# A change to a kernel

A Trainium2 kernel in Tile. Each change is traced through the code before it is run; then its result is given, and at the end why.

## The inputs

From the reference program:

~~~python
D_MODEL = 2048
BATCH = 1
SEQ = 256
DEPTH = 2
CHUNK = 64
Q_BLOCK = 128
HEAD_DIM = 128
N_HEADS = D_MODEL // HEAD_DIM
SB_HEADS = N_HEADS // 2
DIFF_HEADS = N_HEADS - SB_HEADS
SB_DIM = HEAD_DIM
DIFF_QK_DIM = HEAD_DIM // 2
DIFF_V_DIM = HEAD_DIM
ROT_DIM = DIFF_QK_DIM // 4
ROPE_THETA = 500000.0
SB_WIDTH = SB_HEADS * SB_DIM
DIFF_QK_WIDTH = DIFF_HEADS * 2 * DIFF_QK_DIM
DIFF_V_WIDTH = DIFF_HEADS * DIFF_V_DIM
MIX_WIDTH = SB_WIDTH + DIFF_V_WIDTH
IN_WIDTH = 3 * SB_WIDTH + 2 * DIFF_QK_WIDTH + DIFF_V_WIDTH
D_FF = (-(-8 * D_MODEL // 3) + 255) // 256 * 256
EPS = 1e-6
kernel_name = "stickbreak_diffattn_hybrid_encoder"
_drawn_inputs = setup_inputs
def setup_inputs(seed: int = 0) -> dict:
    key = jax.random.key(seed)
    ks = jax.random.split(key, 16)
    f32 = jnp.float32
    def nrm(k, shape, fan_in):
        return jax.random.normal(k, shape, f32) * (fan_in ** -0.5)
    def gain(k, shape):
        return 1.0 + 0.02 * jax.random.normal(k, shape, f32)
    return {
        "x": jax.random.normal(ks[0], (BATCH, SEQ, D_MODEL), f32),
        "w_in": nrm(ks[1], (DEPTH, D_MODEL, IN_WIDTH), D_MODEL),
        "w_o": nrm(ks[2], (DEPTH, MIX_WIDTH, D_MODEL), MIX_WIDTH),
        "sb_out_norm": gain(ks[3], (DEPTH, SB_HEADS, SB_DIM)),
        "diff_subln": gain(ks[4], (DEPTH, DIFF_HEADS, DIFF_V_DIM)),
        "lambda_q1": 0.1 * jax.random.normal(ks[5], (DEPTH, DIFF_QK_DIM), f32),
        "lambda_k1": 0.1 * jax.random.normal(ks[6], (DEPTH, DIFF_QK_DIM), f32),
        "lambda_q2": 0.1 * jax.random.normal(ks[7], (DEPTH, DIFF_QK_DIM), f32),
        "lambda_k2": 0.1 * jax.random.normal(ks[8], (DEPTH, DIFF_QK_DIM), f32),
        "pre_mix_norm": gain(ks[9], (DEPTH, D_MODEL)),
        "post_mix_norm": gain(ks[10], (DEPTH, D_MODEL)),
        "pre_ffn_norm": gain(ks[11], (DEPTH, D_MODEL)),
        "post_ffn_norm": gain(ks[12], (DEPTH, D_MODEL)),
        "w_gate": nrm(ks[13], (DEPTH, D_MODEL, D_FF), D_MODEL),
        "w_up": nrm(ks[14], (DEPTH, D_MODEL, D_FF), D_MODEL),
        "w_down": nrm(ks[15], (DEPTH, D_FF, D_MODEL), D_FF),
    }
def setup_inputs(seed=0):
    import zlib
    import numpy as np
    out = dict(_drawn_inputs(seed))
    spreads = {}
    factors = {'sb_out_norm': 3.381, 'diff_subln': 4.005, 'post_ffn_norm': 3.664}
    for name, (base, spread) in spreads.items():
        noise = np.random.default_rng([zlib.crc32(name.encode()), seed]).standard_normal(out[name].shape)
        drawn = base * np.exp(spread * noise) if base else spread * noise
        out[name] = __import__('jax').numpy.asarray(drawn.astype(out[name].dtype))
    for name, factor in factors.items():
        out[name] = (out[name] * factor).astype(out[name].dtype)
    return out
~~~

## The kernel

This version passes the check below. Parts that the changes do not touch are left out, as marked.

~~~python
import math
from contextlib import ExitStack
import concourse.bass as bass
import concourse.tile as tile
from concourse import mybir
from concourse._compat import with_exitstack
from concourse.masks import make_identity
F32 = mybir.dt.float32
F32R = mybir.dt.float32r
BF16 = mybir.dt.bfloat16
AF = mybir.ActivationFunctionType
ALU = mybir.AluOpType
AX = mybir.AxisListType
PSUM = bass.MemoryType.PSUM
P = 128
D = 2048
S = 256
L = 2
NT = S // P
KT = D // P
NH = 8
FF = 5632
CW = 512
EPS = 1e-6
NEG = -1e30
LOOKAHEAD = 4
PACE = 2
DEFER = 8
DEFER_ACT = 5
URGENT = 50
TAIL = 3
KP_O = (4, 5, 6, 7, 0, 1, 2, 3)
SEVEN = (2, 4, 6)
FIRST_SEVEN = (4, 6)
FIRST_ORDER = (0, 1, 3, 2, 4, 5, 6, 7)
OPENING = (
    ("x", 0, 0), ("w", 1, 0), ("x", 0, 1), ("mm", 0, 0), ("w", 2, 0), ("x", 1, 0), ("mm", 1, 0), ("mm", 0, 1),
    ("w", 3, 0), ("x", 1, 1), ("mm", 1, 1), ("mm", 2, 0), ("w", 4, 0), ("x", 0, 2), ("mm", 2, 1), ("mm", 3, 0),
    ("w", 5, 0), ("x", 1, 2), ("mm", 3, 1), ("x", 0, 3), ("w", 6, 0), ("x", 1, 3),
)
def lambda_init(layer):
    return 0.8 - 0.6 * math.exp(-0.3 * layer)
@with_exitstack
def kernel_body(
# ... lines 45 to 64 left out
):
    nc = tc.nc
    const = ctx.enter_context(tc.tile_pool(name="const", bufs=1))
    small = ctx.enter_context(tc.tile_pool(name="small", bufs=4))
    wpool = ctx.enter_context(tc.tile_pool(name="wpool", bufs=1))
    ps = ctx.enter_context(tc.tile_pool(name="ps", bufs=1, space=PSUM))
    def acc_bank(name):
        return ps.tile([P, CW], F32, tag="acc", bufs=4, name=name)
    def bank(name):
        return ps.tile([P, CW], F32, tag="b", bufs=3, name=name)
    def last_bank(name):
        return ps.tile([P, CW], F32, tag="o", bufs=1, name=name)
    def four_banks(odd, names):
        makers = (bank, bank, bank, last_bank) if odd else (acc_bank,) * 4
        return [make(n) for make, n in zip(makers, names)]
    stream = []
    def queue_pair(w2d, kp, c):
        stream.append(
            w2d[kp * 2 * P : (kp + 1) * 2 * P, c * CW : (c + 1) * CW].rearrange("(k p) n -> p k n", p=P)
        )
        return len(stream) - 1
    plan = []
    sevens = set()
    for l in range(L):
        lay = {"in": {}, "o": {}, "gate": {}, "up": {}, "down": {}}
# ... lines 90 to 101 left out
        for c, kp in order_o:
            lay["o"][c, kp] = queue_pair(w_o[l], kp, c)
        for c in range(FF // CW):
            for kp in FIRST_ORDER if c == 0 else range(KT // 2):
                lay["gate"][c, kp] = queue_pair(w_gate[l], kp, c)
                lay["up"][c, kp] = queue_pair(w_up[l], kp, c)
                if kp in (FIRST_SEVEN if c == 0 else SEVEN):
                    sevens.add(lay["up"][c, kp])
        for half in range(2):
            for kp in range(FF // P // 2):
                for c in (2 * half, 2 * half + 1):
                    lay["down"][c, kp] = queue_pair(w_down[l], kp, c)
        plan.append(lay)
    ready = {}
    raws, loads = [], []
    fed = [0]
    def fetch(upto):
        while len(raws) < min(upto, len(stream)):
            i = len(raws)
            raw = wpool.tile([P, 2, CW], F32, tag="raw", bufs=4, name=f"raw{i}")
            loads.append(nc.sync.dma_start(raw, stream[i]))
            raws.append(raw)
    mix_pool = [None]
    def mixed_weights(i):
        g, u = raws[i - 1], raws[i]
        sums = [mix_pool[0].tile([P, 2, CW], F32, tag="T", bufs=2, name=f"T{i}_{j}") for j in range(2)]
        t1, t3, t2, t4 = sums[0][:, 0, :], sums[0][:, 1, :], sums[1][:, 0, :], sums[1][:, 1, :]
# ... lines 129 to 131 left out
        hi = wpool.tile([P, 2, CW], F32R, tag="hi", bufs=6, name=f"hi{i}")
        lo = wpool.tile([P, 2, CW], F32R, tag="lo", bufs=6, name=f"lo{i}")
# ... lines 134 to 136 left out
        for j in range(2):
            th = mix_pool[0].tile([P, 2, CW], F32R, tag="Th", bufs=3, name=f"Th{i}_{j}")
            nc.scalar.activation(th, sums[j], AF.Copy)
            tl = mix_pool[0].tile([P, 2, CW], F32R, tag="Tl", bufs=3, name=f"Tl{i}_{j}")
            nc.vector.tensor_tensor(out=tl, in0=sums[j], in1=th.bitcast(F32), op=ALU.subtract)
            parts += [(th[:, k, :], tl[:, k, :]) for k in range(2)]
        b22, t1, t3, t2, t4 = parts
        return {"b22": b22, "t1": t1, "t2": t2, "t3": t3, "t4": t4}
    def feed(upto):
        fetch(upto)
        while fed[0] < min(upto, len(stream)):
# ... lines 148 to 153 left out
            hi = wpool.tile([P, 2, CW], F32R, tag="hi", bufs=6, name=f"hi{i}")
            nc.scalar.activation(hi, raw, AF.Copy)
            lo = wpool.tile([P, 2, CW], F32R, tag="lo", bufs=6, name=f"lo{i}")
# ... lines 157 to 159 left out
    def in_turn():
        return tc.issue_after(loads[-1].ins)
    def weights(i, ahead):
        feed(i + 1 + ahead)
        return ready[i]
    def exp_ln_tables():
        tc.keep_in_program_order(nc.scalar.preload_act_table_set("natural_log_exp_and_others"))
# ... lines 167 to 170 left out
    for t in range(NT):
        xt = const.tile([P, D], F32, name=f"x{t}")
        xs.append(xt)
    def load_x(t, h):
        cols = slice(h * D // 2, (h + 1) * D // 2)
        nc.sync.dma_start(xs[t][:, cols], xv[t][:, cols])
    rows0 = const.tile([32, P], F32, name="rows0")
    rows = const.tile([64, P], F32, name="rows")
    nc.sync.dma_start(rows0, pre_mix_norm.rearrange("l (k p) -> (l k) p", p=P))
    load_x(0, 0)
    fetch(1)
# ... lines 182 to 187 left out
    rope_sb = const.tile([P, NT, 32], F32, name="rope_sb")
    nc.sync.dma_start(rope_sb, rope.rearrange("(t p) c -> p t c", p=P))
    ident = const.tile([P, P], F32, name="ident")
    make_identity(nc, ident)
    gains = const.tile([P, 96], F32, name="gains")
    def gain_columns(src, a):
        n = src.shape[0]
        tb = bank(f"gains_ps{a}")
        nc.tensor.transpose(tb[:, 0:n], src, ident[0:n, 0:n])
        nc.vector.tensor_copy(gains[:, a : a + n], tb[:, 0:n])
    gain_columns(rows0, 0)
    lams = const.tile([P, 4, L * 64], F32, name="lams")
    negones = const.tile([P, P], F32, name="negones")
    negone = const.tile([P, P], F32R, name="negone")
    negtri = const.tile([P, P], F32R, name="negtri")
    ident16 = const.tile([P, P], BF16, name="ident16")
    hidden = const.tile([P, P], BF16, name="hidden")
    lamsign = const.tile([P, L, 4], F32, name="lamsign")
    def late_constants():
        nc.sync.dma_start(rows[0:32, :], pre_ffn_norm.rearrange("l (k p) -> (l k) p", p=P))
        nc.sync.dma_start(rows[32:48, :], sb_out_norm.rearrange("l h p -> (l h) p"))
        nc.sync.dma_start(rows[48:64, :], diff_subln.rearrange("l h p -> (l h) p"))
        for i, v in enumerate((lambda_q1, lambda_k1, lambda_q2, lambda_k2)):
            nc.sync.dma_start(lams[:, i, :], v.rearrange("l d -> (l d)").partition_broadcast(P))
        nc.gpsimd.memset(negones, -1.0)
        nc.vector.tensor_copy(negone, negones)
        nc.gpsimd.affine_select(
            out=negones, in_=negones, compare_op=ALU.is_ge, fill=0.0, base=0, pattern=[[-1, P]], channel_multiplier=1
        )
        nc.vector.tensor_copy(negtri, negones)
        nc.vector.tensor_copy(ident16, ident)
        nc.gpsimd.memset(hidden, NEG)
        nc.gpsimd.affine_select(
            out=hidden, in_=hidden, compare_op=ALU.is_ge, fill=0.0, base=0, pattern=[[-1, P]], channel_multiplier=1
        )
        gain_columns(rows, 32)
        nc.gpsimd.memset(lamsign, 1.0)
        lprod = const.tile([P, 2, L * 64], F32, name="lprod")
        lsum = const.tile([P, 2, L], F32, name="lsum")
        for i in range(2):
            nc.vector.tensor_tensor(out=lprod[:, i, :], in0=lams[:, 2 * i, :], in1=lams[:, 2 * i + 1, :], op=ALU.mult)
            nc.vector.tensor_reduce(
                out=lsum[:, i, :], in_=lprod[:, i, :].rearrange("p (l d) -> p l d", l=L), axis=AX.X, op=ALU.add
            )
        nc.scalar.activation(lsum, lsum, AF.Exp)
        for l in range(L):
            c0 = 80 + l * NH
            nc.vector.tensor_scalar_mul(gains[:, c0 : c0 + NH], gains[:, c0 : c0 + NH], 1.0 - lambda_init(l))
            for q in range(2):
                col = lamsign[:, l, 2 * q + 1 : 2 * q + 2]
                nc.vector.tensor_tensor(out=col, in0=lsum[:, 1, l : l + 1], in1=lsum[:, 0, l : l + 1], op=ALU.subtract)
                nc.vector.tensor_scalar_add(col, col, -lambda_init(l))
    eps = const.tile([P, 1], F32, name="eps")
    nc.gpsimd.memset(eps, EPS)
    def rsqrt(dst, src, inv, nm):
        n = dst.shape[-1]
        m = small.tile([P, 2, 4], F32, tag="rsq", bufs=4, name=f"rsq_{nm}")
        u, ms = m[:, 0, 0:n], m[:, 1, 0:n]
        nc.scalar.activation(u, src, AF.Ln, scale=inv, bias=eps)
        nc.scalar.activation(dst, u, AF.Exp, scale=-0.5)
        nc.vector.tensor_scalar(out=ms, in0=src, scalar1=inv, scalar2=EPS, op0=ALU.mult, op1=ALU.add)
        nc.vector.tensor_tensor(out=u, in0=dst, in1=dst, op=ALU.mult)
        nc.vector.tensor_tensor(out=u, in0=u, in1=ms, op=ALU.mult)
        nc.vector.tensor_scalar(out=u, in0=u, scalar1=-0.5, scalar2=1.5, op0=ALU.mult, op1=ALU.add)
        nc.vector.tensor_tensor(out=dst, in0=dst, in1=u, op=ALU.mult)
    def transposed(t, g0, tiles, cols=range(4)):
        for cg in cols:
            pb = bank(f"xT_ps{t}_{cg}")
            for j in range(4):
                k = cg * 4 + j
                nc.tensor.transpose(pb[:, j * P : (j + 1) * P], xs[t][:, k * P : (k + 1) * P], ident)
            for j in range(4):
                k = cg * 4 + j
                rounded = nc.scalar.activation(
                    tiles[k][:, 0, t * P : (t + 1) * P], pb[:, j * P : (j + 1) * P], AF.Copy, scale=gains[:, g0 + k : g0 + k + 1]
                )
            for j in range(4):
                k = cg * 4 + j
                rest = nc.vector.scalar_tensor_tensor(
                    out=tiles[k][:, 1, t * P : (t + 1) * P],
                    in0=pb[:, j * P : (j + 1) * P],
                    scalar=gains[:, g0 + k : g0 + k + 1],
                    in1=tiles[k][:, 0, t * P : (t + 1) * P].bitcast(F32),
                    op0=ALU.mult,
                    op1=ALU.subtract,
                )
        return rounded, rest
    def x_tiles(nm):
        return [wpool.tile([P, 2, S], F32R, tag="xT", bufs=KT, name=f"{nm}_{k}") for k in range(KT)]
    def inv_rms(t, pool, nm):
        ss = small.tile([P, 1], F32, tag="ssx", name=f"ssx_{nm}_{t}")
        part = small.tile([P, 4], F32, tag="ssp", name=f"ssp_{nm}_{t}")
        for h in range(4):
            junk = pool.tile([P, CW], F32, tag="t2", name=f"junk_{nm}_{t}_{h}")
            nc.scalar.activation(junk, xs[t][:, h * CW : (h + 1) * CW], AF.Square, accum_out=part[:, h : h + 1])
        nc.vector.tensor_reduce(out=ss, in_=part, axis=AX.X, op=ALU.add)
        rs = small.tile([P, 3], F32, tag="rs", bufs=4, name=f"rs_{nm}_{t}")
        rsqrt(rs[:, 0:1], ss, 1.0 / D, f"{nm}_{t}")
        return rs
    clock = [0]
    running = []
    def start(gen, n=1):
        running.append([clock[0] + n, gen])
    def tick():
        clock[0] += 1
        for e in list(running):
            if e[0] <= clock[0]:
                try:
                    n = next(e[1])
                    e[0] = clock[0] + (PACE if n is None else n)
                except StopIteration:
                    running.remove(e)
    def run_until(done):
        while not done():
            tick()
    def unit(accs, stat, i, kp, toks, first, last, ahead=LOOKAHEAD):
        hi, lo = weights(i, ahead)
        for kk in range(2):
            tick()
            k = 2 * kp + kk
            for t in toks:
                st = stat[k]
                sh, sl = st[:, 0, t * P : (t + 1) * P], st[:, 1, t * P : (t + 1) * P]
                a = accs[t]
                nc.tensor.matmul(a, sh, hi[:, kk, :], start=first and kk == 0, stop=False)
                nc.tensor.matmul(a, sh, lo[:, kk, :], start=False, stop=False)
                nc.tensor.matmul(a, sl, hi[:, kk, :], start=False, stop=last and kk == 1)
    def evac_chunk(pool, acc, mg, ssm, gpost, c, t, nm, mpool=None):
        junk = pool.tile([P, CW], F32, tag="t2", name=f"jm_{nm}_{t}_{c}")
        nc.scalar.activation(junk, acc, AF.Square, accum_out=ssm[t][:, c : c + 1])
        if c % 2 == 0:
            mg[t, c // 2] = (mpool or pool).tile([P, 2, CW], F32, tag="qk", bufs=4, name=f"mg_{nm}_{t}_{c}")
        m = mg[t, c // 2][:, c % 2, :]
        nc.vector.tensor_tensor(out=m, in0=acc, in1=gpost[:, c * CW : (c + 1) * CW], op=ALU.mult)
    def rescale(mg, ssm, t, nm, then=None):
        tot = small.tile([P, 2], F32, tag="tot", name=f"tot_{nm}_{t}")
        nc.vector.tensor_reduce(out=tot[:, 0:1], in_=ssm[t], axis=AX.X, op=ALU.add)
        rsqrt(tot[:, 1:2], tot[:, 0:1], 1.0 / D, f"{nm}_{t}_p")
        for c in range(4):
            sl = xs[t][:, c * CW : (c + 1) * CW]
            nc.vector.scalar_tensor_tensor(
                out=sl, in0=mg[t, c // 2][:, c % 2, :], scalar=tot[:, 1:2], in1=sl, op0=ALU.mult, op1=ALU.add
            )
            if then is not None:
                then(t, c)
    def store(t, c):
        cols = slice(c * CW, (c + 1) * CW)
        nc.sync.dma_start(ov[t][:, cols], xs[t][:, cols])
    def norm_pair(pool, ob, mix, mixed, h0, gcol, nm):
        ss = small.tile([P, 4], F32, tag="oss", name=f"oss_{nm}")
        for i in range(4):
            junk = pool.tile([P, CW], F32, tag="t2", name=f"jo_{nm}_{i}")
            nc.scalar.activation(junk[:, 0:P], ob[:, i * P : (i + 1) * P], AF.Square, accum_out=ss[:, i : i + 1])
        yield
        rs = small.tile([P, 4], F32, tag="ors", name=f"ors_{nm}")
        rsqrt(rs, ss, 1.0 / P, nm)
        on = pool.tile([P, 4, P], F32, tag="t2", name=f"on_{nm}")
# ... lines 345 to 365 left out
    def attend(pool, kind, l, g, st, mix, mixed):
        for hp in range(2):
# ... lines 368 to 370 left out
            ob = ps.tile([P, CW], F32, tag="o", bufs=1, name=f"o_{nm}")
# ... lines 372 to 384 left out
    def stick_weights(pool, l, g, st):
        q, k = st["q"], st["k"]
        for hp in range(2):
# ... lines 388 to 402 left out
            a = pool.tile([P, 2 * (S + P)], F32, tag="a", bufs=2, name=f"a_{nm}")
# ... lines 404 to 412 left out
            ah = pool.tile([P, 2 * (S + P)], F32R, tag="ah", bufs=1, name=f"ah_{nm}")
            nc.scalar.activation(ah, a, AF.Copy)
            al = pool.tile([P, 2 * (S + P)], F32R, tag="al", bufs=1, name=f"al_{nm}")
# ... lines 416 to 425 left out
            w = pool.tile([P, 2 * (S + P)], F32, tag="w", bufs=3, name=f"w_{nm}")
# ... lines 427 to 436 left out
    def diff_weights(pool, l, g, st):
        q, k = st["q"], st["k"]
        for hp in range(2):
            w = pool.tile([P, 2 * (S + P)], F32, tag="w", bufs=3, name=f"pT_{l}_{g}_{hp}")
            for j in range(2):
# ... lines 442 to 454 left out
                mx = small.tile([P, 4], F32, tag="mx", name=f"mx_{nm}")
# ... lines 456 to 467 left out
                e = pool.tile([P, 2, S + P], F32, tag="a", bufs=2, name=f"e_{nm}")
                sm = small.tile([P, 4], F32, tag="sm", name=f"sm_{nm}")
# ... lines 470 to 502 left out
    def rotate(pool, tok, t, nm):
        v16 = tok.rearrange("p (h d) -> p h d", d=64)[:, :, 0:16]
        ra = pool.tile([P, NH, 16], F32, tag="ra", bufs=2, name=f"ra_{nm}")
        rb = pool.tile([P, NH, 16], F32, tag="rb", bufs=2, name=f"rb_{nm}")
        def table(a, b):
            return rope_sb[:, t, a:b].unsqueeze(1).to_broadcast([P, NH, b - a])
        eng = nc.gpsimd
        eng.tensor_tensor(out=ra, in0=v16, in1=table(0, 16), op=ALU.mult)
        eng.tensor_tensor(out=rb[:, :, 0:8], in0=v16[:, :, 8:16], in1=table(16, 24), op=ALU.mult)
        eng.tensor_tensor(out=rb[:, :, 8:16], in0=v16[:, :, 0:8], in1=table(24, 32), op=ALU.mult)
        eng.tensor_tensor(out=v16, in0=ra, in1=rb, op=ALU.add)
    def mixer_in(pool, l, rs, xT, mix, mixed):
        st = None
        for n, c in enumerate(plan[l]["chunks"]):
# ... lines 517 to 530 left out
            elif n == 0:
                for t in range(NT):
                    for kp in kps[:4]:
                        unit(accs, xT, plan[l]["in"][c, kp], kp, (t,), kp == 0, False)
                kps = kps[4:]
            for kp in kps:
                unit(accs, xT, plan[l]["in"][c, kp], kp, range(NT), kp == 0, kp == KT // 2 - 1)
            if n == 0:
                if l == 0:
                    with tc.issue_after(marks[0].ins), tc.issue_after(marks[1].ins), in_turn():
                        late_constants()
                        rs = [inv_rms(t, pool, "in0") for t in range(NT)]
                for t in range(NT):
                    nc.vector.tensor_scalar_mul(rs[t][:, 1:2], rs[t][:, 0:1], 1.0 / math.sqrt(P))
                    nc.vector.tensor_scalar_mul(rs[t][:, 2:3], rs[t][:, 0:1], 1.0 / 8.0)
            if kind in (0, 3):
                st = {"w": {}}
            if kind in (2, 5):
                v = pool.tile([P, NT, CW], F32, tag="v", bufs=2, name=f"v{l}_{c}")
                for t in range(NT):
                    nc.scalar.activation(v[:, t, :], accs[t], AF.Copy, scale=rs[t][:, 0:1])
                st["v"] = v
# ... lines 553 to 555 left out
            st[key] = pool.tile([P, 4, S], F32, tag="qk", bufs=4, name=f"{key}T{l}_{c}")
            toks = []
            for t in range(NT):
                tok = pool.tile([P, CW], F32, tag="t2", name=f"tok{l}_{c}_{t}")
# ... lines 560 to 563 left out
            def flip(st=st, tT=st[key], toks=toks, c=c, kind=kind, g=g):
                for t in range(NT):
                    pb = bank(f"qkT_ps{l}_{c}_{t}")
                    for j in range(4):
                        nc.tensor.transpose(pb[:, j * P : (j + 1) * P], toks[t][:, j * P : (j + 1) * P], ident)
                    nc.vector.tensor_copy(tT[:, :, t * P : (t + 1) * P], pb.rearrange("p (h q) -> p h q", h=4))
                    yield 1
                if kind == 1:
                    start(stick_weights(pool, l, g, st))
                    start(attend(pool, "sb", l, g, st, mix, mixed))
                if kind == 4:
                    start(diff_weights(pool, l, g, st))
                    start(attend(pool, "df", l, g, st, mix, mixed))
            start(flip(), DEFER)
    def load_gain(pool, v, nm):
        gp = pool.tile([P, D], F32, tag="gpost", bufs=1, name=f"gpost_{nm}")
        with in_turn():
            nc.sync.dma_start(gp, v.partition_broadcast(P))
        return gp
    xT = None
    for l in range(L):
        pool = tc.alloc_tile_pool(name=f"att{l}", bufs=6, reuse_waits="tile")
        if l == 0:
            xT = x_tiles("xT0")
            rs = None
        mix = [pool.tile([P, 2, S], F32R, tag="mix", bufs=KT, name=f"mix{l}_{k}") for k in range(KT)]
        mixed = set()
        mixer_in(pool, l, rs, xT, mix, mixed)
        gpost = load_gain(pool, post_mix_norm[l], f"mix{l}")
        mg = {}
        ssm = [small.tile([P, 4], F32, tag="ssm", name=f"ssm_o{l}_{t}") for t in range(NT)]
        accs = {(c, t): acc_bank(f"o{l}_{c}_{t}") for c in (0, 1) for t in range(NT)}
        for c, kp in plan[l]["order_o"][:16]:
# ... lines 597 to 601 left out
        xT = x_tiles(f"xF{l}")
# ... lines 603 to 621 left out
        with tc.high_priority(offset=URGENT):
            evac_chunk(pool, accs[1], mg, ssm, gpost, 3, 1, f"o{l}")
            rescale(mg, ssm, 1, f"o{l}", lambda t, c: transposed(t, 32 + l * KT, xT, cols=(c,)))
        rs = [inv_rms(t, pool, f"ffn{l}") for t in range(NT)]
        pool.release()
        pool = tc.alloc_tile_pool(name=f"ffn{l}", bufs=6, reuse_waits="tile")
        gu = tc.alloc_tile_pool(name=f"gu{l}", bufs=1, reuse_waits="tile")
        mix_pool[0] = gu
        act = []
        forms = {}
        def token_sums(kp):
            f = pool.tile([P, 2, S], F32, tag="t2", name=f"f{l}_{kp}")
            for kk in range(2):
                st = xT[2 * kp + kk]
                nc.vector.tensor_tensor(out=f[:, kk, :], in0=st[:, 0, :].bitcast(F32), in1=st[:, 1, :].bitcast(F32), op=ALU.add)
            a11, a21, a12, a22 = f[:, 0, 0:P], f[:, 0, P:S], f[:, 1, 0:P], f[:, 1, P:S]
            s = pool.tile([P, 4, P], F32, tag="t2", name=f"s{l}_{kp}")
            nc.vector.tensor_tensor(out=s[:, 0, :], in0=a21, in1=a22, op=ALU.subtract)
            nc.vector.tensor_tensor(out=s[:, 1, :], in0=s[:, 0, :], in1=a11, op=ALU.subtract)
            nc.vector.tensor_tensor(out=s[:, 2, :], in0=a11, in1=a21, op=ALU.subtract)
            nc.vector.tensor_tensor(out=s[:, 3, :], in0=s[:, 1, :], in1=a12, op=ALU.add)
            sh = gu.tile([P, 4, P], F32R, tag="sh", bufs=len(SEVEN), name=f"sh{l}_{kp}")
            nc.scalar.activation(sh, s, AF.Copy)
            sl = gu.tile([P, 4, P], F32R, tag="sl", bufs=len(SEVEN), name=f"sl{l}_{kp}")
            nc.vector.tensor_tensor(out=sl, in0=s, in1=sh.bitcast(F32), op=ALU.subtract)
            forms[kp] = (sh, sl)
        def product(a, stat, moving, first, last):
            sh, sl = stat
            hi, lo = moving
            nc.tensor.matmul(a, sh, hi, start=first, stop=False)
            nc.tensor.matmul(a, sh, lo, start=False, stop=False)
            nc.tensor.matmul(a, sl, hi, start=False, stop=last)
        def eight(banks, c, kp, toks, first, last):
            g, u = weights(plan[l]["gate"][c, kp], LOOKAHEAD), weights(plan[l]["up"][c, kp], LOOKAHEAD)
            for kk in range(2):
                st = xT[2 * kp + kk]
                for t in toks:
                    tick()
                    stat = (st[:, 0, t * P : (t + 1) * P], st[:, 1, t * P : (t + 1) * P])
                    for col, (hi, lo) in enumerate((g, u)):
                        product(banks[2 * t + col], stat, (hi[:, kk, :], lo[:, kk, :]), first and kk == 0, last and kk == 1)
        def seven(banks, extra, c, kp, first, last):
            hi, lo = weights(plan[l]["gate"][c, kp], LOOKAHEAD)
            m = weights(plan[l]["up"][c, kp], LOOKAHEAD)
            e, o = xT[2 * kp], xT[2 * kp + 1]
            sh, sl = forms[kp]
            s1, s2, s3, s4 = ((sh[:, j, :], sl[:, j, :]) for j in range(4))
            p1, p6, p7, q5 = extra
            todo = (
                (p1, (e[:, 0, 0:P], e[:, 1, 0:P]), (hi[:, 0, :], lo[:, 0, :]), first, last),
                (banks[0], (o[:, 0, 0:P], o[:, 1, 0:P]), (hi[:, 1, :], lo[:, 1, :]), False, False),
                (q5, s1, m["t1"], first, last),
                (p7, s3, m["t3"], first, last),
                (p6, s2, m["t2"], first, last),
                (banks[1], s4, m["b22"], False, False),
                (banks[2], (o[:, 0, P:S], o[:, 1, P:S]), m["t4"], False, False),
            )
            for n, job in enumerate(todo):
                if n % 2 == 0:
                    tick()
                product(*job)
        for c in range(FF // CW):
            banks = four_banks(c % 2, [f"c{q}_{l}_{c}" for q in ("11", "12", "21", "22")])
            mine = FIRST_SEVEN if c == 0 else SEVEN
            order = FIRST_ORDER if c == 0 else tuple(range(KT // 2))
            if c == 0:
                for t in range(NT):
                    for kp in order[:2]:
                        eight(banks, c, kp, (t,), kp == order[0], False)
                for kp in SEVEN:
                    token_sums(kp)
                order = order[2:]
            extra = None
            for kp in order:
                if kp not in mine:
                    eight(banks, c, kp, range(NT), kp == 0, kp == order[-1])
                    continue
                if kp == mine[0]:
                    extra = four_banks(1 - c % 2, [f"{q}_{l}_{c}" for q in ("p1", "p6", "p7", "q5")])
                seven(banks, extra, c, kp, kp == mine[0], kp == mine[-1])
                if kp == mine[-1]:
                    p1, p6, p7, q5 = extra
                    w = [pool.tile([P, CW], F32, tag="t2", name=f"w{j}_{l}_{c}") for j in range(4)]
                    nc.scalar.copy(w[0], p1)
                    nc.vector.tensor_tensor(out=w[1], in0=p6, in1=w[0], op=ALU.add)
                    nc.vector.tensor_tensor(out=w[2], in0=p7, in1=w[1], op=ALU.add)
                    nc.vector.tensor_tensor(out=w[1], in0=q5, in1=w[1], op=ALU.subtract)
                    nc.vector.tensor_tensor(out=w[3], in0=q5, in1=w[2], op=ALU.subtract)
            at = pool.tile([P, 4, S], F32, tag="act", bufs=FF // CW, name=f"act{l}_{c}")
            act.append(at)
            sg = [w[0], w[2]]
            for t, u in ((0, w[1]), (1, w[3])):
                nc.vector.tensor_tensor(out=sg[t], in0=banks[2 * t], in1=sg[t], op=ALU.add)
                nc.scalar.activation(sg[t], sg[t], AF.Silu, scale=rs[t][:, 0:1])
                nc.vector.tensor_tensor(out=u, in0=banks[2 * t + 1], in1=u, op=ALU.add)
                nc.vector.scalar_tensor_tensor(out=sg[t], in0=u, scalar=rs[t][:, 0:1], in1=sg[t], op0=ALU.mult, op1=ALU.mult)
            def flip(sg=sg, at=at, c=c):
                for t in range(NT):
                    pb = (bank if c % 2 else acc_bank)(f"actT_ps{l}_{c}_{t}")
                    for j in range(4):
                        nc.tensor.transpose(pb[:, j * P : (j + 1) * P], sg[t][:, j * P : (j + 1) * P], ident)
                    nc.scalar.copy(at[:, :, t * P : (t + 1) * P], pb.rearrange("p (k q) -> p k q", k=4))
                    yield 1
            start(flip(), DEFER_ACT)
        gu.release()
        dn = tc.alloc_tile_pool(name=f"dn{l}", bufs=4, reuse_waits="tile")
        exp_ln_tables()
        gpost = load_gain(dn, post_ffn_norm[l], f"ffn{l}")
        mg = {}
        ssm = [small.tile([P, 4], F32, tag="ssm", name=f"ssm_d{l}_{t}") for t in range(NT)]
        nkp = FF // P // 2
        xT = x_tiles(f"xI{l}") if l + 1 < L else None
        for half in range(2):
            split = {}
            def prep(kp):
                if kp in split or kp >= nkp:
                    return
                src = act[kp // 2][:, 2 * (kp % 2) : 2 * (kp % 2) + 2, :]
                jh = dn.tile([P, 2, S], F32R, tag="jh", bufs=4, name=f"jh{l}_{half}_{kp}")
                nc.scalar.activation(jh, src, AF.Copy)
                jl = dn.tile([P, 2, S], F32R, tag="jl", bufs=4, name=f"jl{l}_{half}_{kp}")
                nc.vector.tensor_tensor(out=jl, in0=src, in1=jh.bitcast(F32), op=ALU.subtract)
                split[kp] = (jh, jl)
            cc = (2 * half, 2 * half + 1)
            got = four_banks(1 - half, [f"dn{l}_{c}_{t}" for c in cc for t in range(NT)])
            accs = {(c, t): got[2 * (c % 2) + t] for c in cc for t in range(NT)}
            def down(kp, toks):
                for n in range(3):
                    prep(kp + n)
                jh, jl = split[kp]
                ws = [weights(plan[l]["down"][c, kp], LOOKAHEAD) for c in cc]
                for kk in range(2):
                    tick()
                    first, last = kp == 0 and kk == 0, kp == nkp - 1 and kk == 1
                    for t in toks:
                        sh, sl = jh[:, kk, t * P : (t + 1) * P], jl[:, kk, t * P : (t + 1) * P]
                        for c, (hi, lo) in zip(cc, ws):
                            nc.tensor.matmul(accs[c, t], sh, hi[:, kk, :], start=first, stop=False)
                            nc.tensor.matmul(accs[c, t], sh, lo[:, kk, :], start=False, stop=False)
                        for c, (hi, lo) in zip(cc, ws):
                            nc.tensor.matmul(accs[c, t], sl, hi[:, kk, :], start=False, stop=last)
            tail = TAIL if half == 1 else 0
            for kp in range(nkp - tail):
                down(kp, range(NT))
            for t in range(NT):
                if not tail:
                    for c in cc:
                        evac_chunk(pool, accs[c, t], mg, ssm, gpost, c, t, f"d{l}", dn)
                    continue
                for c in cc:
                    for kp in range(nkp - tail, nkp):
                        tick()
                        prep(kp)
                        jh, jl = split[kp]
                        hi, lo = weights(plan[l]["down"][c, kp], LOOKAHEAD)
                        for kk in range(2):
                            sh, sl = jh[:, kk, t * P : (t + 1) * P], jl[:, kk, t * P : (t + 1) * P]
                            last = kp == nkp - 1 and kk == 1
                            nc.tensor.matmul(accs[c, t], sh, hi[:, kk, :], start=False, stop=False)
                            nc.tensor.matmul(accs[c, t], sh, lo[:, kk, :], start=False, stop=False)
                            nc.tensor.matmul(accs[c, t], sl, hi[:, kk, :], start=False, stop=last)
                    with tc.high_priority(offset=URGENT):
                        evac_chunk(pool, accs[c, t], mg, ssm, gpost, c, t, f"d{l}", dn)
                with tc.high_priority(offset=URGENT):
                    rescale(mg, ssm, t, f"d{l}", store if xT is None else lambda t, c: transposed(t, (l + 1) * KT, xT, cols=(c,)))
        if l + 1 < L:
            rs = [inv_rms(t, pool, f"in{l + 1}") for t in range(NT)]
        dn.release()
        pool.release()
_INS = [
    "x", "w_in", "w_o", "sb_out_norm", "diff_subln", "lambda_q1", "lambda_k1", "lambda_q2", "lambda_k2",
    "pre_mix_norm", "post_mix_norm", "pre_ffn_norm", "post_ffn_norm", "w_gate", "w_up", "w_down",
]
_OUTS = [((1, 256, 2048), "float32")]
def _rope_table():
    import numpy as np
    inv = (np.float32(500000.0) ** (-np.arange(0, 16, 2, dtype=np.float32) / np.float32(16))).astype(np.float32)
    ang = np.arange(S, dtype=np.float32)[:, None] * inv[None, :]
    cos, sin = np.cos(ang), np.sin(ang)
    return np.concatenate([cos, cos, -sin, sin], axis=1).astype(np.float32)
def kernel(**inputs):
# ... lines 803 to 810 left out
    for name, a in feeds:
        arrays[f"in_{name}_dram"] = a
        args.append(nc.dram_tensor(f"in_{name}_dram", a.shape, _mybir.dt.from_np(a.dtype), kind="ExternalInput").ap())
    for i, (shape, dtype) in enumerate(_OUTS):
        dt = _mybir.dt.from_np(_np.dtype(dtype))
        args.append(nc.dram_tensor(f"out_{i}_dram", shape, dt, kind="ExternalOutput").ap())
# ... lines 817 to 819 left out
    got = tuple(r.results[0][f"out_{i}_dram"] for i in range(len(_OUTS)))
    return got[0]
~~~

## The check

Each version is built for the chip and then run in the instruction-level simulator with its race detector on. The run must end, and the outputs must be finite and agree with the reference within bounds. A version can fail by a data race, a semaphore race, a deadlock, NaN or inf, wrong values, a read of memory that it has not written, or a refusal by the build. The simulator fills memory that was never written with NaN and refuses most reads of bytes that still belong to an earlier tile. Tile gives a tile its slot at its first write; tiles of one tag take their slots in the order in which the code first writes them, while other ready work may be reordered; a deadlock over slots is found when the kernel is built.

## Change 1, to the kernel above

~~~diff
--- before.py
+++ after.py
@@ -33,6 +33,8 @@
 SEVEN = (2, 4, 6)
 FIRST_SEVEN = (4, 6)
 FIRST_ORDER = (0, 1, 3, 2, 4, 5, 6, 7)
+FORM_AT = {1: 4, 3: 6, 5: 2}
+DOWN_SEVEN = (2, 5, 8, 11, 14, 17)
 OPENING = (
     ("x", 0, 0), ("w", 1, 0), ("x", 0, 1), ("mm", 0, 0), ("w", 2, 0), ("x", 1, 0), ("mm", 1, 0), ("mm", 0, 1),
     ("w", 3, 0), ("x", 1, 1), ("mm", 1, 1), ("mm", 2, 0), ("w", 4, 0), ("x", 0, 2), ("mm", 2, 1), ("mm", 3, 0),
@@ -111,6 +113,8 @@
             for kp in range(FF // P // 2):
                 for c in (2 * half, 2 * half + 1):
                     lay["down"][c, kp] = queue_pair(w_down[l], kp, c)
+                if kp in DOWN_SEVEN:
+                    sevens.add(lay["down"][2 * half + 1, kp])
         plan.append(lay)
     ready = {}
     raws, loads = [], []
@@ -174,8 +178,16 @@
     def load_x(t, h):
         cols = slice(h * D // 2, (h + 1) * D // 2)
         nc.sync.dma_start(xs[t][:, cols], xv[t][:, cols])
-    rows0 = const.tile([32, P], F32, name="rows0")
-    rows = const.tile([64, P], F32, name="rows")
+    x_pool = [None]
+    def new_x_pool(nm):
+        if x_pool[0] is not None:
+            x_pool[0].release()
+        x_pool[0] = tc.alloc_tile_pool(name=nm, bufs=1, side="right", reuse_waits="tile")
+        return x_pool[0]
+    new_x_pool("x0")
+    setup = tc.alloc_tile_pool(name="setup", bufs=1, side="right", reuse_waits="tile")
+    rows0 = setup.tile([32, P], F32, name="rows0")
+    rows = setup.tile([64, P], F32, name="rows")
     nc.sync.dma_start(rows0, pre_mix_norm.rearrange("l (k p) -> (l k) p", p=P))
     load_x(0, 0)
     fetch(1)
@@ -196,8 +208,8 @@
         nc.tensor.transpose(tb[:, 0:n], src, ident[0:n, 0:n])
         nc.vector.tensor_copy(gains[:, a : a + n], tb[:, 0:n])
     gain_columns(rows0, 0)
-    lams = const.tile([P, 4, L * 64], F32, name="lams")
-    negones = const.tile([P, P], F32, name="negones")
+    lams = setup.tile([P, 4, L * 64], F32, name="lams")
+    negones = setup.tile([P, P], F32, name="negones")
     negone = const.tile([P, P], F32R, name="negone")
     negtri = const.tile([P, P], F32R, name="negtri")
     ident16 = const.tile([P, P], BF16, name="ident16")
@@ -222,8 +234,8 @@
         )
         gain_columns(rows, 32)
         nc.gpsimd.memset(lamsign, 1.0)
-        lprod = const.tile([P, 2, L * 64], F32, name="lprod")
-        lsum = const.tile([P, 2, L], F32, name="lsum")
+        lprod = setup.tile([P, 2, L * 64], F32, name="lprod")
+        lsum = setup.tile([P, 2, L], F32, name="lsum")
         for i in range(2):
             nc.vector.tensor_tensor(out=lprod[:, i, :], in0=lams[:, 2 * i, :], in1=lams[:, 2 * i + 1, :], op=ALU.mult)
             nc.vector.tensor_reduce(
@@ -273,7 +285,7 @@
                 )
         return rounded, rest
     def x_tiles(nm):
-        return [wpool.tile([P, 2, S], F32R, tag="xT", bufs=KT, name=f"{nm}_{k}") for k in range(KT)]
+        return [x_pool[0].tile([P, 2, S], F32R, tag="xT", bufs=KT, name=f"{nm}_{k}") for k in range(KT)]
     def inv_rms(t, pool, nm):
         ss = small.tile([P, 1], F32, tag="ssx", name=f"ssx_{nm}_{t}")
         part = small.tile([P, 4], F32, tag="ssp", name=f"ssp_{nm}_{t}")
@@ -312,13 +324,19 @@
                 nc.tensor.matmul(a, sh, hi[:, kk, :], start=first and kk == 0, stop=False)
                 nc.tensor.matmul(a, sh, lo[:, kk, :], start=False, stop=False)
                 nc.tensor.matmul(a, sl, hi[:, kk, :], start=False, stop=last and kk == 1)
-    def evac_chunk(pool, acc, mg, ssm, gpost, c, t, nm, mpool=None):
+    def evac_chunk(pool, acc, mg, ssm, gpost, c, t, nm):
         junk = pool.tile([P, CW], F32, tag="t2", name=f"jm_{nm}_{t}_{c}")
         nc.scalar.activation(junk, acc, AF.Square, accum_out=ssm[t][:, c : c + 1])
         if c % 2 == 0:
-            mg[t, c // 2] = (mpool or pool).tile([P, 2, CW], F32, tag="qk", bufs=4, name=f"mg_{nm}_{t}_{c}")
+            mg[t, c // 2] = pool.tile([P, 2, CW], F32, tag="qk", bufs=4, name=f"mg_{nm}_{t}_{c}")
         m = mg[t, c // 2][:, c % 2, :]
         nc.vector.tensor_tensor(out=m, in0=acc, in1=gpost[:, c * CW : (c + 1) * CW], op=ALU.mult)
+    def evac_sum(pool, acc, mg, ssm, gpost, c, t, nm):
+        m = mg[t, c // 2][:, c % 2, :]
+        nc.vector.tensor_tensor(out=m, in0=acc, in1=m, op=ALU.add)
+        junk = pool.tile([P, CW], F32, tag="t2", name=f"jm_{nm}_{t}_{c}")
+        nc.scalar.activation(junk, m, AF.Square, accum_out=ssm[t][:, c : c + 1])
+        nc.vector.tensor_tensor(out=m, in0=m, in1=gpost[:, c * CW : (c + 1) * CW], op=ALU.mult)
     def rescale(mg, ssm, t, nm, then=None):
         tot = small.tile([P, 2], F32, tag="tot", name=f"tot_{nm}_{t}")
         nc.vector.tensor_reduce(out=tot[:, 0:1], in_=ssm[t], axis=AX.X, op=ALU.add)
@@ -539,6 +557,7 @@
                 if l == 0:
                     with tc.issue_after(marks[0].ins), tc.issue_after(marks[1].ins), in_turn():
                         late_constants()
+                        setup.release()
                         rs = [inv_rms(t, pool, "in0") for t in range(NT)]
                 for t in range(NT):
                     nc.vector.tensor_scalar_mul(rs[t][:, 1:2], rs[t][:, 0:1], 1.0 / math.sqrt(P))
@@ -580,6 +599,46 @@
         with in_turn():
             nc.sync.dma_start(gp, v.partition_broadcast(P))
         return gp
+    def product(a, stat, moving, first, last):
+        sh, sl = stat
+        hi, lo = moving
+        nc.tensor.matmul(a, sh, hi, start=first, stop=False)
+        nc.tensor.matmul(a, sh, lo, start=False, stop=False)
+        nc.tensor.matmul(a, sl, hi, start=False, stop=last)
+    def token_sums(pool, spool, bufs, a11, a12, a21, a22, nm):
+        s = pool.tile([P, 4, P], F32, tag="t2", name=f"s{nm}")
+        nc.vector.tensor_tensor(out=s[:, 0, :], in0=a21, in1=a22, op=ALU.subtract)
+        nc.vector.tensor_tensor(out=s[:, 1, :], in0=s[:, 0, :], in1=a11, op=ALU.subtract)
+        nc.vector.tensor_tensor(out=s[:, 2, :], in0=a11, in1=a21, op=ALU.subtract)
+        nc.vector.tensor_tensor(out=s[:, 3, :], in0=s[:, 1, :], in1=a12, op=ALU.add)
+        sh = spool.tile([P, 4, P], F32R, tag="sh", bufs=bufs, name=f"sh{nm}")
+        nc.scalar.activation(sh, s, AF.Copy)
+        sl = spool.tile([P, 4, P], F32R, tag="sl", bufs=bufs, name=f"sl{nm}")
+        nc.vector.tensor_tensor(out=sl, in0=s, in1=sh.bitcast(F32), op=ALU.subtract)
+        return [(sh[:, j, :], sl[:, j, :]) for j in range(4)]
+    def seven_products(banks, extra, sums, a11, a12, a22, hi, lo, m, first, last):
+        s1, s2, s3, s4 = sums
+        p1, p6, p7, q5 = extra
+        todo = (
+            (p1, a11, (hi[:, 0, :], lo[:, 0, :]), first, last),
+            (banks[0], a12, (hi[:, 1, :], lo[:, 1, :]), False, False),
+            (q5, s1, m["t1"], first, last),
+            (p7, s3, m["t3"], first, last),
+            (p6, s2, m["t2"], first, last),
+            (banks[1], s4, m["b22"], False, False),
+            (banks[2], a22, m["t4"], False, False),
+        )
+        for n, job in enumerate(todo):
+            if n % 2 == 0:
+                tick()
+            product(*job)
+    def shared_part(extra, w):
+        p1, p6, p7, q5 = extra
+        nc.scalar.copy(w[0], p1)
+        nc.vector.tensor_tensor(out=w[1], in0=p6, in1=w[0], op=ALU.add)
+        nc.vector.tensor_tensor(out=w[2], in0=p7, in1=w[1], op=ALU.add)
+        nc.vector.tensor_tensor(out=w[1], in0=q5, in1=w[1], op=ALU.subtract)
+        nc.vector.tensor_tensor(out=w[3], in0=q5, in1=w[2], op=ALU.subtract)
     xT = None
     for l in range(L):
         pool = tc.alloc_tile_pool(name=f"att{l}", bufs=6, reuse_waits="tile")
@@ -629,28 +688,12 @@
         mix_pool[0] = gu
         act = []
         forms = {}
-        def token_sums(kp):
+        def pair_sums(kp):
             f = pool.tile([P, 2, S], F32, tag="t2", name=f"f{l}_{kp}")
             for kk in range(2):
                 st = xT[2 * kp + kk]
                 nc.vector.tensor_tensor(out=f[:, kk, :], in0=st[:, 0, :].bitcast(F32), in1=st[:, 1, :].bitcast(F32), op=ALU.add)
-            a11, a21, a12, a22 = f[:, 0, 0:P], f[:, 0, P:S], f[:, 1, 0:P], f[:, 1, P:S]
-            s = pool.tile([P, 4, P], F32, tag="t2", name=f"s{l}_{kp}")
-            nc.vector.tensor_tensor(out=s[:, 0, :], in0=a21, in1=a22, op=ALU.subtract)
-            nc.vector.tensor_tensor(out=s[:, 1, :], in0=s[:, 0, :], in1=a11, op=ALU.subtract)
-            nc.vector.tensor_tensor(out=s[:, 2, :], in0=a11, in1=a21, op=ALU.subtract)
-            nc.vector.tensor_tensor(out=s[:, 3, :], in0=s[:, 1, :], in1=a12, op=ALU.add)
-            sh = gu.tile([P, 4, P], F32R, tag="sh", bufs=len(SEVEN), name=f"sh{l}_{kp}")
-            nc.scalar.activation(sh, s, AF.Copy)
-            sl = gu.tile([P, 4, P], F32R, tag="sl", bufs=len(SEVEN), name=f"sl{l}_{kp}")
-            nc.vector.tensor_tensor(out=sl, in0=s, in1=sh.bitcast(F32), op=ALU.subtract)
-            forms[kp] = (sh, sl)
-        def product(a, stat, moving, first, last):
-            sh, sl = stat
-            hi, lo = moving
-            nc.tensor.matmul(a, sh, hi, start=first, stop=False)
-            nc.tensor.matmul(a, sh, lo, start=False, stop=False)
-            nc.tensor.matmul(a, sl, hi, start=False, stop=last)
+            forms[kp] = token_sums(pool, gu, len(SEVEN), f[:, 0, 0:P], f[:, 1, 0:P], f[:, 0, P:S], f[:, 1, P:S], f"{l}_{kp}")
         def eight(banks, c, kp, toks, first, last):
             g, u = weights(plan[l]["gate"][c, kp], LOOKAHEAD), weights(plan[l]["up"][c, kp], LOOKAHEAD)
             for kk in range(2):
@@ -664,22 +707,8 @@
             hi, lo = weights(plan[l]["gate"][c, kp], LOOKAHEAD)
             m = weights(plan[l]["up"][c, kp], LOOKAHEAD)
             e, o = xT[2 * kp], xT[2 * kp + 1]
-            sh, sl = forms[kp]
-            s1, s2, s3, s4 = ((sh[:, j, :], sl[:, j, :]) for j in range(4))
-            p1, p6, p7, q5 = extra
-            todo = (
-                (p1, (e[:, 0, 0:P], e[:, 1, 0:P]), (hi[:, 0, :], lo[:, 0, :]), first, last),
-                (banks[0], (o[:, 0, 0:P], o[:, 1, 0:P]), (hi[:, 1, :], lo[:, 1, :]), False, False),
-                (q5, s1, m["t1"], first, last),
-                (p7, s3, m["t3"], first, last),
-                (p6, s2, m["t2"], first, last),
-                (banks[1], s4, m["b22"], False, False),
-                (banks[2], (o[:, 0, P:S], o[:, 1, P:S]), m["t4"], False, False),
-            )
-            for n, job in enumerate(todo):
-                if n % 2 == 0:
-                    tick()
-                product(*job)
+            a11, a12, a22 = (e[:, 0, 0:P], e[:, 1, 0:P]), (o[:, 0, 0:P], o[:, 1, 0:P]), (o[:, 0, P:S], o[:, 1, P:S])
+            seven_products(banks, extra, forms[kp], a11, a12, a22, hi, lo, m, first, last)
         for c in range(FF // CW):
             banks = four_banks(c % 2, [f"c{q}_{l}_{c}" for q in ("11", "12", "21", "22")])
             mine = FIRST_SEVEN if c == 0 else SEVEN
@@ -688,11 +717,11 @@
                 for t in range(NT):
                     for kp in order[:2]:
                         eight(banks, c, kp, (t,), kp == order[0], False)
-                for kp in SEVEN:
-                    token_sums(kp)
                 order = order[2:]
             extra = None
-            for kp in order:
+            for n, kp in enumerate(order):
+                if c == 0 and n in FORM_AT:
+                    pair_sums(FORM_AT[n])
                 if kp not in mine:
                     eight(banks, c, kp, range(NT), kp == 0, kp == order[-1])
                     continue
@@ -700,13 +729,8 @@
                     extra = four_banks(1 - c % 2, [f"{q}_{l}_{c}" for q in ("p1", "p6", "p7", "q5")])
                 seven(banks, extra, c, kp, kp == mine[0], kp == mine[-1])
                 if kp == mine[-1]:
-                    p1, p6, p7, q5 = extra
                     w = [pool.tile([P, CW], F32, tag="t2", name=f"w{j}_{l}_{c}") for j in range(4)]
-                    nc.scalar.copy(w[0], p1)
-                    nc.vector.tensor_tensor(out=w[1], in0=p6, in1=w[0], op=ALU.add)
-                    nc.vector.tensor_tensor(out=w[2], in0=p7, in1=w[1], op=ALU.add)
-                    nc.vector.tensor_tensor(out=w[1], in0=q5, in1=w[1], op=ALU.subtract)
-                    nc.vector.tensor_tensor(out=w[3], in0=q5, in1=w[2], op=ALU.subtract)
+                    shared_part(extra, w)
             at = pool.tile([P, 4, S], F32, tag="act", bufs=FF // CW, name=f"act{l}_{c}")
             act.append(at)
             sg = [w[0], w[2]]
@@ -724,15 +748,15 @@
                     yield 1
             start(flip(), DEFER_ACT)
         gu.release()
+        mix_pool[0] = new_x_pool(f"sums{l}")
         dn = tc.alloc_tile_pool(name=f"dn{l}", bufs=4, reuse_waits="tile")
         exp_ln_tables()
         gpost = load_gain(dn, post_ffn_norm[l], f"ffn{l}")
         mg = {}
         ssm = [small.tile([P, 4], F32, tag="ssm", name=f"ssm_d{l}_{t}") for t in range(NT)]
         nkp = FF // P // 2
-        xT = x_tiles(f"xI{l}") if l + 1 < L else None
         for half in range(2):
-            split = {}
+            split, forms = {}, {}
             def prep(kp):
                 if kp in split or kp >= nkp:
                     return
@@ -742,15 +766,19 @@
                 jl = dn.tile([P, 2, S], F32R, tag="jl", bufs=4, name=f"jl{l}_{half}_{kp}")
                 nc.vector.tensor_tensor(out=jl, in0=src, in1=jh.bitcast(F32), op=ALU.subtract)
                 split[kp] = (jh, jl)
+                if kp in DOWN_SEVEN:
+                    a11, a12, a21, a22 = src[:, 0, 0:P], src[:, 1, 0:P], src[:, 0, P:S], src[:, 1, P:S]
+                    forms[kp] = token_sums(pool, dn, 2, a11, a12, a21, a22, f"{l}_{half}_{kp}")
             cc = (2 * half, 2 * half + 1)
-            got = four_banks(1 - half, [f"dn{l}_{c}_{t}" for c in cc for t in range(NT)])
-            accs = {(c, t): got[2 * (c % 2) + t] for c in cc for t in range(NT)}
+            got = four_banks(1 - half, [f"dn{l}_{c}_{t}" for t in range(NT) for c in cc])
+            accs = {(c, t): got[2 * t + c % 2] for c in cc for t in range(NT)}
             def down(kp, toks):
                 for n in range(3):
                     prep(kp + n)
                 jh, jl = split[kp]
                 ws = [weights(plan[l]["down"][c, kp], LOOKAHEAD) for c in cc]
                 for kk in range(2):
+                    tick()
                     tick()
                     first, last = kp == 0 and kk == 0, kp == nkp - 1 and kk == 1
                     for t in toks:
@@ -760,13 +788,33 @@
                             nc.tensor.matmul(accs[c, t], sh, lo[:, kk, :], start=False, stop=False)
                         for c, (hi, lo) in zip(cc, ws):
                             nc.tensor.matmul(accs[c, t], sl, hi[:, kk, :], start=False, stop=last)
+            def down_seven(kp):
+                for n in range(3):
+                    prep(kp + n)
+                jh, jl = split[kp]
+                a11, a12, a22 = ((jh[:, kk, cols], jl[:, kk, cols]) for kk, cols in ((0, slice(0, P)), (1, slice(0, P)), (1, slice(P, S))))
+                hi, lo = weights(plan[l]["down"][cc[0], kp], LOOKAHEAD)
+                m = weights(plan[l]["down"][cc[1], kp], LOOKAHEAD)
+                seven_products(got, extra, forms[kp], a11, a12, a22, hi, lo, m, kp == DOWN_SEVEN[0], kp == DOWN_SEVEN[-1])
             tail = TAIL if half == 1 else 0
             for kp in range(nkp - tail):
-                down(kp, range(NT))
+                if kp not in DOWN_SEVEN:
+                    down(kp, range(NT))
+                    continue
+                if kp == DOWN_SEVEN[0]:
+                    extra = four_banks(half, [f"{q}_d{l}_{half}" for q in ("p1", "p6", "p7", "q5")])
+                down_seven(kp)
+                if kp == DOWN_SEVEN[-1]:
+                    for t in range(NT):
+                        mg[t, half] = dn.tile([P, 2, CW], F32, tag="qk", bufs=4, name=f"mg_d{l}_{t}_{half}")
+                    shared_part(extra, [mg[t, half][:, j, :] for t in range(NT) for j in range(2)])
+            if half == 1 and l + 1 < L:
+                new_x_pool(f"x{l + 1}")
+                xT = x_tiles(f"xI{l}")
             for t in range(NT):
                 if not tail:
                     for c in cc:
-                        evac_chunk(pool, accs[c, t], mg, ssm, gpost, c, t, f"d{l}", dn)
+                        evac_sum(pool, accs[c, t], mg, ssm, gpost, c, t, f"d{l}")
                     continue
                 for c in cc:
                     for kp in range(nkp - tail, nkp):
@@ -781,11 +829,13 @@
                             nc.tensor.matmul(accs[c, t], sh, lo[:, kk, :], start=False, stop=False)
                             nc.tensor.matmul(accs[c, t], sl, hi[:, kk, :], start=False, stop=last)
                     with tc.high_priority(offset=URGENT):
-                        evac_chunk(pool, accs[c, t], mg, ssm, gpost, c, t, f"d{l}", dn)
+                        evac_sum(pool, accs[c, t], mg, ssm, gpost, c, t, f"d{l}")
                 with tc.high_priority(offset=URGENT):
                     rescale(mg, ssm, t, f"d{l}", store if xT is None else lambda t, c: transposed(t, (l + 1) * KT, xT, cols=(c,)))
         if l + 1 < L:
             rs = [inv_rms(t, pool, f"in{l + 1}") for t in range(NT)]
+        if l + 1 == L:
+            x_pool[0].release()
         dn.release()
         pool.release()
 _INS = [
~~~

### Trace

1. The diff, in order.
- `FORM_AT` and `DOWN_SEVEN` are added; `sevens` gains the odd-column stream entry of six down pairs per half.
- `x_pool`/`new_x_pool` hold the `xT` tag on the right side. `setup` takes rows0, rows, lams, negones, lprod and lsum, and is released after `late_constants()`.
- `evac_chunk` loses `mpool`; `evac_sum` adds a bank to `mg`.
- `product`, `token_sums`, `seven_products` and `shared_part` are hoisted; `pair_sums` wraps the sums.
- Gate sums now follow `FORM_AT`.
- After `gu.release()`, `mix_pool[0] = new_x_pool(f"sums{l}")`. The old `xT = x_tiles(...) if l + 1 < L else None` goes.
- `prep` adds `forms`; `got` is reordered to t-major; `down` ticks twice; `down_seven` and `extra` are new.
- `xT` is made under `if half == 1 and l + 1 < L`; the last x pool is released at the end.

2. Does any `forms[kp]` get read before it is made? At c == 0 the remaining order is (3, 2, 4, 5, 6, 7). n = 1 makes 4, used at n = 2. n = 3 makes 6, used at n = 4. n = 5 makes 2, first used at c = 1. For the down part, `down_seven(2)` calls `prep(2..4)`, and `prep(2)` already ran in `down(0)`; the tag `sh` has 2 buffers. kp 5 is prepared at kp 3, after the reads of kp 2. kp 17 is prepared at kp 15, while 14 has been used. Two slots are enough.

3. Is `mix_pool` right for each mixed weight? Let B be the first down index. The last gate pair asks for at most `feed(B-1+1+4)`, so entries reach B+3. The first mixed down entry is B+5 (kp 2, odd column), fed after `sums{l}` exists. In half 1 the last is kp 17. The pool swap comes after kp 18, whose reads and feeding are past it. The next mixed entry belongs to layer 1's gate part, four pairs in, when `gu` is set again. The feed bodies are partly left out, but the index arithmetic is printed.

4. Are the seven-product banks mapped correctly? `got` is [(c0,t0),(c1,t0),(c0,t1),(c1,t1)], matching c11, c12, c21, c22. `accs[c,t] = got[2*t + c%2]` agrees. `shared_part` receives `mg` views in order t0j0, t0j1, t1j0, t1j1, so w[0] = p1, w[1] = q5-(p6+p1), w[2] = p7+p6+p1 and w[3] = q5-w[2], the former assignment. Each bank has its `start` at kp 0, and the `extra` banks at kp 2. Each tile fills its own bank, so no `first_mm` clears another group, as the Trainium skill's PSUM page requires.

5. Do the banks rotate without a cycle? Half 0 holds b, b, b, o and takes four acc banks for `extra`. `shared_part` reads the latter at kp 17. Half 1 takes acc for `got` and b/o for `extra` at kp 2, after half 0's evacuations have been written. The last gate block (c = 10) uses acc plus b/o and its flip uses acc, started with delay 5; the ticks of the down loop run it before the acc tiles of `extra`. The queue order holds.

6. Operands of `evac_sum`: `in0=acc` in PSUM, `in1=m` in SBUF, one PSUM input for VectorE. `m` is written by `shared_part` at kp 17 first. Legal and ordered.

7. Space in the down phase, in KiB per partition: wpool 16+24+24 = 64; x or sums 32; ffn act 44 + t2 12 = 56; dn 8+16+8+8+4+4 = 48; const about 18.7. That makes about 218.7 plus `small`. The old gate phase held 64+32+56+44 and const with the setup tiles, about 219.3 plus `small`, and it passed. The new gate phase is about 4.6 smaller. No overflow follows from the printed sizes; the attention pool's total is partly hidden, and its surroundings do not grow.

8. Pool stacking on the right: x0, then setup on top; setup is released first, then x0 at `sums0`. `sums0` goes before `x1`, and `x1` before `sums1`. Last in, first out is kept.

9. What does `xT` name in each layer's down part? Layer 0: `xT = x_tiles("xF0")` from x0, then x0 is released at `sums0`; at half 1 `x1` is opened and `xT` becomes the xI0 tiles. `rescale` writes those, which layer 1 reads. Sound.
Layer 1: `xT = x_tiles("xF1")` from `x1`. `new_x_pool("sums1")` releases `x1`. The guard `if half == 1 and l + 1 < L` is 1 + 1 < 2, false. No printed line sets `xT` to None any more; `xT = None` stands only before the layer loop, and the gate part of layer 1 needs `xT` non-None, so hidden lines cannot have left it None.

10. Consequence: `store if xT is None else lambda ...` takes the lambda in layer 1. `store` is never called, and it is the printed writer of `ov`. Instead `transposed(t, 32, xT, ...)` writes and reads xF1_0 to xF1_15 after the release of their pool. `gains` column 32 exists, so nothing is out of range there.

11. How does it show first? The xF1 slots are to be given to `sums1`, whose T/Th/Tl tiles are needed from kp 2 on. A tile's release depends on all its accessors. The new accessors are the transposes in `rescale`, which need the `mg` values, which need the down products at kp 2 to 17, which need the `sums1` tiles, which need the release of xF1. That is a closed ring. If the builder instead rejects a use after release, the build refuses; if it admits it, the output stays NaN. All three are failures.

12. Weighing: steps 2 to 8 close. The fault of steps 9 to 11 is certain on every schedule: the output is never stored, and the stale tiles are used behind their pool's release. The ring over slots would be met at the build, before any output is compared, so a deadlock is forecast, with a build refusal and NaN output as the alternatives.

Verdict before the run: it deadlocks (chance of passing: 3 in 100).

### Result

The version deadlocked.

~~~text
DeadlockException: Deadlock detected!
Tile jh1_0_6_17633 (needed by I-17634, InstActivation from kernel.py::765) is waiting for a slot of tag 'jh' of pool 'dn1' (bufs=4); all of that tag's slots are held by jh1_0_2_17414, jh1_0_3_17477, jh1_0_4_17533, jh1_0_5_17570.
Tile sh1_0_8_17719 (needed by I-17720, InstActivation from kernel.py::615) is waiting for a slot of tag 'sh' of pool 'dn1' (bufs=2); all of that tag's slots are held by sh1_0_2_17423, sh1_0_5_17579.
Tile raw708_17637 (needed by I-17638, InstDMACopy from kernel.py::126) is waiting for a slot of tag 'raw' of pool 'wpool' (bufs=4); all of that tag's slots are held by raw700_17427, raw701_17433, raw706_17583, raw707_17589.
If the tiles on a line above must be live at the same time, raise bufs= for their tag or give some of them another tag.
  line 867, in kernel: with _tile.TileContext(nc) as tc:
~~~

## Trying a fix

Steps 9 to 11 found it: `jh1_0_2`, `sh1_0_2`, `raw700` and `raw701` belong to kp 2 of layer 1, whose mixed entry 701 needs `sums1`. The repair clears `xT` before the halves, restoring the removed `else None`, so that `rescale` takes `store`.

~~~diff
--- before.py
+++ after.py
@@ -756,4 +756,5 @@
         ssm = [small.tile([P, 4], F32, tag="ssm", name=f"ssm_d{l}_{t}") for t in range(NT)]
         nkp = FF // P // 2
+        xT = None
         for half in range(2):
             split, forms = {}, {}
~~~

With `xT` cleared, the last `rescale` calls `store`, so no late access holds the `xF1` tiles and `sums1` can take their space. Layer 0 still sets `xT` after opening `x1`, and no gate product is left to read the old name. What remains is a fault that the build stop hid: a race around the new right-side pools, or rounding in the seven-product down sums. Space does not change, so a pass is likely. Chance of passing: 88 in 100.

The patched version passed the check.

The run confirms that clearing `xT` ends the deadlock and that the rest of the change passes in the simulator, so neither the race nor the rounding fault named in the forecast appeared. The patched version was not run on a chip. The patch cures the fault for the check. It gives up no part of the change and adds no wait to layer 0, whose `xT` is set again in half 1. No other printed place needs the same mend.

## Why change 1 failed

The rule is that a tile's release waits for all its accessors, which comes from Tile's dependency tracking. So work that depends on the pool opened in its place must not touch a released pool's tile. Before the change two lines kept this: `else None` sent the last `rescale` to `store`, and the `xT` tag lay in `wpool`, which no pool of the down part replaced.

On a chip. The build stops while the instructions are being ordered, so no program exists and nothing reaches a chip.

The trace in hindsight. Steps 9 and 11 decided it, and both hold. Step 11 left open a refusal for use after release and NaN output; the result settles that the build stopped in a slot deadlock. The message prints neither xF1 nor `sums1`, so the link through that pool rests on the code and on the pass once `xT` is cleared. Steps 3 and 9 touch left-out lines and say so. The conclusions of steps 5, 7 and 8 on banks, space and pool order gain support from the patched version, which keeps those lines.

To carry over. When a change moves or guards an assignment that also served as a flag in the last loop trip, follow the name's value through that trip, and check that no tile of a released pool is accessed by work that depends on the pool opened in its place.
